# A change to a kernel

A Trainium2 kernel in raw Bass. Each change is traced through the code before it is run; then its result is given, and at the end why.

## The inputs

From the reference program:

~~~python
D_MODEL = 1024
BATCH = 1
SEQ = 256
DEPTH = 1
N_HEADS = 8
HEAD_DIM = 64
ATTN_WIDTH = N_HEADS * HEAD_DIM
ROPE_THETA = 10000.0
MOBA_BLOCK = 256
MOBA_TOPK = 3
Q_CHUNK = 64
SSM_GROUP_SIZE = 16
SSM_GROUPS = 32
SSM_WIDTH = SSM_GROUPS * SSM_GROUP_SIZE
SSM_STATE = 64
DT_MIN = 0.001
DT_MAX = 0.1
IN_WIDTH = SSM_WIDTH + 3 * ATTN_WIDTH + 2 * D_MODEL
N_EXPERTS = 32
TOP_K = 4
D_FF = D_MODEL
SWIGLU_ALPHA = 1.702
SWIGLU_LIMIT = 7.0
MOE_BLOCK = 128
NORM_EPS = 1e-6
NEG_INF = -1e30
DEPTH_2 = 4
N_MIXERS = 3
N_CONV_LAYERS = (DEPTH_2 + 2) // 3
N_POOL_LAYERS = (DEPTH_2 + 1) // 3
N_ATTN_LAYERS = DEPTH_2 // 3
CONV_WIDTH = 3
POOL_WINDOWS = (2, 4, 8, 16)
N_POOL_GROUPS = len(POOL_WINDOWS)
POOL_GROUP_CH = D_MODEL // N_POOL_GROUPS
HEAD_DIM_2 = 128
N_HEADS_2 = D_MODEL // (2 * HEAD_DIM_2)
Q_BLOCK = 128
NUM_BUCKETS = 32
MAX_DISTANCE = 128
D_FF_2 = ((8 * D_MODEL // 3 + 255) // 256) * 256
EPS = 1e-6
_drawn_inputs = setup_inputs
def setup_inputs(seed=0):
    out = dict(first_inputs(seed))
    for name, value in second_inputs(seed + 1).items():
        if name != "x":
            out[name + "_2"] = value
    return out
def setup_inputs(seed=0):
    import zlib
    import numpy as np
    out = dict(_drawn_inputs(seed))
    spreads = {}
    factors = {'ssm_lam_re': 8.0, 'b_gate': 8.0, 'b_up': 8.0, 'b_down': 8.0, 'lambda_k1_2': 8.0}
    for name, (base, spread) in spreads.items():
        noise = np.random.default_rng([zlib.crc32(name.encode()), seed]).standard_normal(out[name].shape)
        drawn = base * np.exp(spread * noise) if base else spread * noise
        out[name] = jnp.asarray(drawn.astype(out[name].dtype))
    for name, factor in factors.items():
        out[name] = (out[name] * factor).astype(out[name].dtype)
    return out
~~~

## The kernel

This version passes the check below. Parts that the changes do not touch are left out, as marked.

~~~python
from contextlib import ExitStack
import numpy as np
import concourse.bass as bass
from concourse import mybir
ALU = mybir.AluOpType
ACT = mybir.ActivationFunctionType
AX_X = mybir.AxisListType.X
F32 = mybir.dt.float32
F32R = mybir.dt.float32r
I32 = mybir.dt.int32
P = 128
T = 256
TT = T // P
D = 1024
KC = D // P
SSM_W = 512
SC = SSM_W // P
GROUPS, STATE, GCH = 32, 64, 16
ST = GROUPS * STATE // P
HEADS, HD = 8, 64
E, TOPK, F = 32, 4, 1024
CAP = 64
HALF = 512
EXTRA = T * TOPK // CAP
BLOCKS = E + EXTRA + 1
# ... lines 26 to 33 left out
HEADS2, HD2 = 4, 128
# ... lines 35 to 38 left out
PADW = 16
PIECE = 16 * P
SLOTS = 12
PRE_SLOTS = 8
RAW = 6
AHEAD = 4
EARLY = 1
EXPERT_PIECES = 12
# ... lines 47 to 53 stand in the diff
class Columns:
    def __init__(self):
        self.n, self.at = 0, {}
    def add(self, name, width):
        self.at[name] = (self.n, width)
        self.n += width
PAR = Columns()
for _name, _w in (("c", KC), ("ada_b", 6 * KC), ("norm_g", 4 * KC), ("lam_re", ST), ("lam_im", ST), ("log_dt", ST),
                  ("b_re", SC * P), ("b_im", SC * P), ("c_re", ST * 32), ("c_im", ST * 32), ("ssm_d", SC),
                  ("router_w", KC * E), ("router_b", E),
                  ("norm_g2", LAYERS * 4 * KC), ("conv_w", 2 * 3 * KC), ("pool_scale", KC), ("lambdas", 4),
# ... lines 65 to 73 stand in the diff
    t = np.arange(T)
    out = np.zeros((TT, P, len(POOL_WINDOWS), T), np.float32)
# ... lines 76 to 87 left out
def constants():
    out = np.zeros((P, CON.n), np.float32)
    def put(name, value):
        at, w = CON.at[name]
# ... lines 92 to 96 left out
    rotate = np.zeros((P, P))
# ... lines 98 to 105 left out
    put("inv_freq", np.tile(freq, P // half)[:, None])
    put("eps", np.full((P, 1), EPS))
    put("slot", np.tile(np.arange(CAP), (P, 1)))
    put("block", np.tile(np.arange(BLOCKS), (P, 1)))
    b = t5_bucket(np.arange(-(T - 1), T))
    put("one_hot", np.tile(np.eye(E), (4, 1)))
# ... lines 112 to 114 left out
class Chain:
    def __init__(self, engine, sem):
        self.engine, self.sem, self.n, self.before = engine, sem, 0, 0
    def __call__(self, instruction):
        self.n += 1
        instruction.then_inc(self.sem, 1)
        self.engine.wait_ge(self.sem, self.before + self.n)
ADA_FIRST = 4
# ... lines 123 to 127 left out
    order = ada[:2 * ADA_FIRST] + [("w_in", t) for t in range(8)]
# ... lines 129 to 134 left out
PRE = order_ahead_of_experts()
FRONT_SPLITS = ("y_a", 0, 1, 2, "y_s", 3, 4, "h0", 5, "h1", 6)
N_PRE = len(PRE)
GATES_AT = 2 * ADA_FIRST + 8
ATTN_AT = GATES_AT + HEADS + 2 * ADA_HEADS
# ... lines 140 to 153 stand in the diff
RESULTS = 2 * LAYERS + 1
def result_signals():
    table, n = [[("out_done", i + 1) for i in range(4)]], 4
    for layer in range(LAYERS):
        first, end = LAYER_AT[layer], LAYER_AT[layer] + MIXER_PIECES[layer]
# ... lines 159 to 172 left out
GAIN_ROW = [k + (k > POOL_RESULT) for k in range(RESULTS)]
GAIN_ROW[POOL_RESULT] += 1
POOL_ROW = POOL_RESULT
# ... lines 176 to 184 left out
def build(nc, io):
    with ExitStack() as ctx:
        sems = {}
        def sem(name):
            if name not in sems:
                sems[name] = ctx.enter_context(nc.semaphore(name))
            return sems[name]
        def sb(name, shape, dt=F32):
            return ctx.enter_context(nc.sbuf_tensor(name, shape, dt))
        with nc.sbuf_tensor("ring", [P, SLOTS, PIECE], F32) as ring:
            pass
        ring_parts = sb("ring_parts", [P, SLOTS, PIECE], F32R)
        with nc.sbuf_tensor("x", [P, KC, T], F32) as x:
            pass
        x_parts = sb("x_parts", [P, KC * T], F32R)
        h = sb("h", [P, KC, T])
        par = sb("par", [P, PAR.n])
        con = sb("con", [P, CON.n])
        with nc.sbuf_tensor("front_rows", [P, PIECE], F32) as front_rows:
            pass
        pos_i = sb("pos_i", [P, T], I32)
        diagonal = sb("diagonal", [P, 4, P])
        rstd = sb("rstd", [P, T])
        rstd_x = sb("rstd_x", [P, T])
        lnv = sb("lnv", [P, T])
        line = sb("line", [HEADS2, 2 * T])
        ada = sb("ada", [P, 6, KC])
        cond_e = sb("cond_e", [P, KC])
        cond = sb("cond", [P, KC])
        ada_sum = sb("ada_sum", [P, 4 * P])
        coef = sb("coef", [P, 4, KC])
        etab = sb("etab", [P, BLOCKS], I32)
        basetab = sb("basetab", [P, BLOCKS])
        starts = sb("starts", [P, E], I32)
        nblk = sb("nblk", [P, 2], I32)
        lam2 = sb("lam2", [P, 2])
        lam_e = sb("lam_e", [P, 2])
        lam = sb("lam", [P, 1])
        subln = sb("subln", [P, 2])
        with nc.sbuf_tensor("arena", [P, ARENA], F32) as arena:
# ... lines 225 to 230 stand in the diff
        def shaped(v, dims):
# ... lines 232 to 236 left out
        def view(at, *dims):
            return shaped(arena[:, at:at + int(np.prod(dims))], dims)
        def parts(at, *dims):
            return shaped(arena_parts[:, at:at + int(np.prod(dims))], dims)
        def pa(name, *dims):
            at, w = PAR.at[name]
            return shaped(par[:, at:at + w], dims)
        def co(name):
            at, w = CON.at[name]
            return con[:, at:at + w]
        def across(v, n):
            return v.unsqueeze(2).broadcast_to([v.shape[0], v.shape[1], n])
        def along(v, n):
            return v.unsqueeze(1).broadcast_to([v.shape[0], n, v.shape[1]])
        mixed = view(0, KC, T)
        squares = view(2048, KC, T)
        ident, ones = co("ident"), co("ones")
        s_wre, s_wim, s_tmp, s_re = (view(n * 1024, 4, T) for n in range(4))
# ... lines 255 to 262 left out
        (ssm_dt, ssm_th, ssm_k, ssm_sa, ssm_ca, ssm_sin, ssm_cos, ssm_ar, ssm_r, lb_re, lb_im, f_re, f_im, ssm_den, ssm_a,
         ssm_b, pw_re, pw_im, pw_a, pw_b) = (view(10240 + n * ST, ST) for n in range(20))
        ssm_rad = view(16144, ST)
        ph_re = ring[:, 8:10, :].rearrange("p a (b t) -> p (a b) t", t=T)
        ph_im = ring[:, 10:12, :].rearrange("p a (b t) -> p (a b) t", t=T)
# ... lines 268 to 298 stand in the diff
        gains = view(2048, 2, D)
        gains_t = ada_sum[:, 0:3 * P]
        mix = shaped(h[:].rearrange("p k t -> p (k t)"), (TT, D))
        unused, unused_x = ada_sum[:], view(15872, D)
        spread_t = lnv[:].rearrange("p (t i) -> p t i", i=P)
        sum_sq, part_sq, rstd_ln, rstd_out, x_sq, x_ln, rstd_t = (
            stats[:, a:b] for a, b in ((0, 4), (4, 6), (6, 8), (8, 10), (10, 12), (12, 14), (14, 16)))
        h2 = (shaped(x_parts[:], (KC, T)), parts(4096, KC, T))
        up = view(6144, KC, T + 2 * PADW)
        cacc = view(8448, KC, T)
        cacc2 = (parts(10496, KC, T), parts(8448, KC, T))
        stage = view(12544, 3, 2, T)
        win = view(12288, TT, len(POOL_WINDOWS), T)
        pooled = (parts(8192, KC, T), parts(10240, KC, T))
# ... lines 313 to 322 left out
        f_g, f_s, f_u = (view(6144 + 512 * n, 2, T) for n in range(3))
        f_a = view(7680, 2, T)
        f_parts = tuple(parts(8192 + 1024 * n, 2, 2, T) for n in range(2))
        psum = ctx.enter_context(nc.psum_tensor("psum", [P, 8, 512], F32))
        def halves(b, n=1):
            return psum[:, b:b + n, :].rearrange("p a (m t) -> p (a m) t", t=T)
        y_a_parts = (parts(4096, SC, T), parts(5120, SC, T))
        y_s_parts = (parts(3072, SC, T), parts(8192, SC, T))
        h_parts = ((parts(12288, 4, T), parts(13312, 4, T)), (parts(10240, 4, T), parts(11264, 4, T)))
# ... lines 332 to 348 stand in the diff
        def low_part(engine, n):
            s = n % RAW
            return engine.tensor_tensor(ring_parts[:, s, :], ring[:, s, :], ring_parts[:, RAW + s, :], ALU.subtract)
        late = sem("late_pieces_read")
        def wide(half):
            return slice(HALF * half, HALF * half + HALF)
# ... lines 355 to 360 left out
        def row(name, index):
            return io[name][bass.ds(index, 1), :, :].rearrange("a p n -> (a p) n")
        block = ctx.enter_context(nc.Block())
        @block.sync
        def _(sp):
            sp.dma_start(con[:, 0:CON_HEAD], io["con"][:, 0:CON_HEAD]).then_inc(sem("con_in"), 16)
            sp.dma_start(par[:, 0:PAR_HEAD], io["par"][:, 0:PAR_HEAD]).then_inc(sem("par_in"), 16)
            for n, (name, t) in enumerate(PRE):
                if n >= PRE_SLOTS:
                    sp.wait_ge(pieces, n + 1 - PRE_SLOTS)
                sp.dma_start(ring[:, n % PRE_SLOTS, :], io[name][t]).then_inc(full[n % PRE_SLOTS], 16)
                if n == 1:
                    sp.dma_start(x[:], io["x"][:]).then_inc(sem("x_in"), 16)
                if n == 2 * ADA_FIRST:
                    sp.dma_start(con[:, CON_HEAD:], io["con"][:, CON_HEAD:]).then_inc(sem("rest_in"), 16)
                    sp.dma_start(par[:, PAR_HEAD:], io["par"][:, PAR_HEAD:]).then_inc(sem("rest_in"), 16)
                    sp.dma_start(pos_i[:], io["pos"][:]).then_inc(sem("rest_in"), 16)
            sp.wait_ge(sem("phases_read"), 1)
            last_use = [(i, i % PRE_SLOTS) for i in range(N_PRE - PRE_SLOTS, N_PRE)]
            last_use += [(ATTN_AT + 2 + i, PRE_SLOTS + i % 4) for i in (3, 4, 5, 6)]
# ... lines 381 to 416 stand in the diff
                sp.dma_start(ring[:, n % RAW, :], io[name][t]).then_inc(late_full[n % RAW], 16)
            for layer in range(LAYERS):
# ... lines 419 to 424 left out
                with sp.Fori(1, FFN_TRIPS) as i:
                    for t in range(FFN_HEAD, FFN_HEAD + FFN_BODY):
                        sp.wait_ge(late, i * FFN_BODY + (n + t + 1 - RAW))
                        sp.dma_start(ring[:, (n + t) % RAW, :], row("w_ffn", i * FFN_BODY + (t0 + t))
                                     ).then_inc(late_full[(n + t) % RAW], 16)
                for t in range(FFN_PIECES - FFN_TAIL, FFN_PIECES):
                    load_late(n + t, "w_ffn", t0 + t)
            for i, (t, half) in enumerate(REGIONS):
                sp.wait_ge(sem("out_ready"), i + 1)
                cols = slice(4 * half, 4 * half + 4)
                sp.dma_start(io["out"][:, cols, tok(t)], x[:, cols, tok(t)]).then_inc(sem("out_written"), 16)
            sp.wait_ge(sem("out_written"), 4 * 16)
        @block.tensor
        def _(pe):
# ... lines 439 to 461 left out
            def next_slot():
                slot = at["piece"] % PRE_SLOTS
# ... lines 464 to 469 left out
            def conditioning(bank, fill=0):
                for half in range(2):
                    slot = next_slot()
# ... lines 473 to 492 left out
            def pair(src, ready=None):
# ... lines 494 to 498 left out
                slot = next_slot()
# ... lines 500 to 541 left out
            def rotate(n):
# ... lines 543 to 545 left out
                src = q_a if n < SC // 2 else k_a
# ... lines 547 to 552 left out
            for half in range(2):
                slot = next_slot()
# ... lines 555 to 593 left out
            def gates_of(head, ahead=()):
                pe.wait_ge(sem("pair_read"), 8 + head)
                slot = next_slot()
# ... lines 597 to 709 left out
            pe.wait_ge(sem("rstd_ready"), 3)
# ... lines 711 to 974 left out
                pe.wait_ge(sem("qk_read"), 8)
# ... lines 976 to 1107 left out
        def _(act):
            go = nc.scalar.activation
            step = Chain(act, sem("act_steps"))
            at = {"norm": 0, "pair": 0, "late_pair": 0, "x": 0}
            def rstd_of(b, dst=rstd):
                at["norm"] += 1
                act.wait_ge(sem("norm_sums"), at["norm"])
                if 1 < at["norm"] <= 4:
                    act.wait_ge(sem("rstd_used"), at["norm"] - 1)
                step(go(lnv[:], psum[:, b, 0:T], ACT.Ln, bias=co("eps"), scale=1.0 / D))
                go(dst[:], lnv[:], ACT.Exp, scale=-0.5).then_inc(sem("rstd_ready"), 1)
            def squares_of(src, waits=None):
                if at["norm"] >= 1:
                    act.wait_ge(sem("norm_sums"), at["norm"])
                for n in range(4):
                    if waits is not None:
                        act.wait_ge(waits[0], waits[1] + 2 * n + 2)
                    cols = slice(2 * n, 2 * n + 2)
                    go(squares[:, cols, :], src[:, cols, :], ACT.Square).then_inc(sem("squares_ready"), 1)
            def x_squares():
                at["x"] += 1
# ... lines 1129 to 1136 stand in the diff
            go(ssm_cos, ssm_ca, ACT.Sin).then_inc(sem("ssm_turn"), 1)
            act.wait_ge(sem("x_in"), 16)
# ... lines 1139 to 1142 left out
            def conditioning_copy(n, bank, piece):
                act.wait_ge(pieces, piece + 2)
                if n >= 2:
                    act.wait_ge(sem("ada_summed"), n - 1)
                go(ada_parts[n % 2], psum[:, bank, :], ACT.Copy).then_inc(sem("ada_copied"), 1)
# ... lines 1148 to 1151 left out
            def shift(norm, row_):
                for c in range(KC):
                    act.wait_ge(sem("h_scaled"), norm * KC + c + 1)
                    go(h[:, c, :], h[:, c, :], ACT.Identity, bias=ada[:, row_, c:c + 1]).then_inc(sem("h_ready"), 1)
# ... lines 1156 to 1159 left out
                    go(squared, halves(at["pair"] % 2), ACT.Square, scale=scale).then_inc(sem("squares_ready"), 1)
                go(dst, halves(at["pair"] % 2), fn, scale=scale).then_inc(sem("pair_read"), 1)
# ... lines 1162 to 1180 left out
            def softmax_exp(head):
# ... lines 1182 to 1184 left out
                for t, m in ((0, P), (1, 2 * P)):
                    last = go(probs[:, t * P:t * P + m], psum[:, 7, t * P:t * P + m], ACT.Exp, bias=sng[:, t:t + 1],
                              scale=HD ** -0.5, accum_out=ssum[:, t:t + 1])
# ... lines 1188 to 1194 left out
            def columns_out(head):
                if head >= 0:
                    act.wait_ge(sem("ada_summed"), ADA_FIRST + head + 1)
                    at_ = 4 * (ADA_FIRST + head)
                    go(ada[:].rearrange("p a c -> p (a c)")[:, at_:at_ + 4], psum[:, 1, 0:4], ACT.Copy).then_inc(sem("ada_read"), 1)
            for head in range(HEADS):
                softmax_exp(head)
                act.wait_ge(pieces, gates_at(head) + 1)
                go(gates[:, 2 * head:2 * head + 2, :], halves(0), ACT.Tanh, scale=0.5).then_inc(sem("pair_read"), 1)
                probs_out(head)
                columns_out(head - 1)
                if head % 2:
                    act.wait_ge(sem("attn_done"), head + 1)
                    go(y_a[:, head // 2, :], psum[:, 6, 0:T], ACT.Copy).then_inc(sem("attn_read"), 1)
                conditioning_copy(ADA_FIRST + head, 1, gates_at(head) + 1)
            columns_out(HEADS - 1)
            def input_high(dst, src):
                go(dst, src, ACT.Copy).then_inc(sem("front_high"), 1)
            def piece_high(i):
                n = ATTN_AT + 2 + i
                act.wait_ge(full[n % PRE_SLOTS], 16 * (n // PRE_SLOTS + 1))
                if i >= 4:
                    act.wait_ge(pieces, n - 4 + 1)
# ... lines 1218 to 1224 stand in the diff
                for which in range(2):
                    act.dma_start(bias_raw[side(half), which, :],
                                  io["bias"][:, which * F + half * HALF:which * F + (half + 1) * HALF]
# ... lines 1228 to 1230 left out
            piece_high(1)
# ... lines 1232 to 1238 stand in the diff
            piece_high(3)
# ... lines 1240 to 1248 left out
            for i in range(4):
                pair_out(mixed[:, 2 * i:2 * i + 2, :], n, scale=1.0 / 8, squared=squares[:, 2 * i:2 * i + 2, :])
                n += 1
                if i == 1:
                    act.wait_ge(sem("bias_in"), 4 * 16)
                    for at_ in (E, 3 * E):
                        go(high[at_:at_ + E], bias_raw[at_:at_ + E], ACT.Copy).then_inc(sem("bias_split"), 1)
                    for at_ in (0, 2 * E):
                        go(bias[at_:at_ + E], bias_raw[at_:at_ + E], ACT.Copy).then_inc(sem("bias_split"), 1)
# ... lines 1258 to 1272 left out
            act.dma_start(b_down[0:E, :], io["bias"][0:E, 2 * F:3 * F]).then_inc(sem("b_down_in"), 16)
# ... lines 1274 to 1294 left out
            def load_gain(row):
                if row >= RESULTS + 1:
                    return
                act.dma_start(gains[:, (row + 1) % 2, :], bass.AP(gain_dram, gain_block(row) * D, [[0, P], [1, D]])
                              ).then_inc(sem(f"gain_in{row % 2}"), 16)
# ... lines 1300 to 1303 left out
            act.dma_start(gain_dram.ap()[0:rows, :], gains_t[:, 0:P]).then_inc(sem("gain_out"), 16)
            for i in range(2):
                act.dma_start(gain_dram.ap()[rows + i * KC:rows + (i + 1) * KC, :], gains_t[0:KC, (i + 1) * P:(i + 2) * P]
                              ).then_inc(sem("gain_out"), 16)
# ... lines 1308 to 1328 left out
            def late_first(n, i=None):
# ... lines 1330 to 1335 left out
                act.wait_ge(late_full[s], arrived if i is None else i * 16 + arrived)
                if n < RAW:
                    act.wait_ge(pieces, blocks * EXPERT_PIECES + (N_PRE + n + 1 - RAW))
                else:
# ... lines 1340 to 1348 stand in the diff
            expert_result(final)
            load_gain(1)
            at["result"] = at["x_norm"] = at["turned"] = 0
            def result_norm(bank, which=range(4)):
# ... lines 1353 to 1355 left out
                for i, (t, half) in enumerate(regions_of(k)):
# ... lines 1357 to 1365 left out
                    else:
                        step(go(rstd_ln[:, t:t + 1], sum_sq[:, 2 * t + 1:2 * t + 2], ACT.Ln, bias=part_sq[:, t:t + 1],
                                scale=1.0 / D))
# ... lines 1369 to 1382 left out
            def next_input(scales, bank, spread):
# ... lines 1384 to 1399 left out
                if at["turned"] == 1:
                    late_first(EARLY + 1)
                at["spread"] = at.get("spread", 0) + 1
                act.wait_ge(sem("rstd_spread"), at["spread"])
                go(rstd_x[:], psum[:, spread, 0:T], ACT.Copy).then_inc(sem("rstd_x_ready"), 1)
            result_norm(0)
            for layer in range(LAYERS):
                n = LAYER_AT[layer]
                if layer in (0, 3):
# ... lines 1409 to 1412 left out
                    for j in range(4):
                        for i in range(3):
                            late_first(n + 3 * j + i + AHEAD)
                        for c in (2 * j, 2 * j + 1):
                            act.wait_ge(sem("conv_ready"), (0 if layer == 0 else KC) + c + 1)
                            go(cacc2[0][:, c, :], cacc[:, c, :], ACT.Copy).then_inc(sem("cacc_high"), 1)
# ... lines 1419 to 1422 left out
                elif layer == POOL_LAYER:
                    x_square(0)
                    step(go(x_ln[:, 0:1], x_sq[:, 0:1], ACT.Ln, bias=co("eps"), scale=1.0 / D))
                    go(rstd_t[:, 0:1], x_ln[:, 0:1], ACT.Exp, scale=-0.5).then_inc(sem("x_rstd_first"), 1)
# ... lines 1427 to 1441 left out
                else:
# ... lines 1443 to 1449 left out
                    for t in range(TT):
                        for half in range(2):
                            go(v2[:, t, half * 512:(half + 1) * 512], psum[:, 2 * t + half, :], ACT.Copy,
                               scale=rstd_t[:, t:t + 1]).then_inc(sem("v2_read"), 1)
                    def scores_exp(i):
                        act.wait_ge(sem("max2_ready"), i + 1)
                        for s in range(2):
                            last = go(p2[i % 2][:, s, :], halves(SCORE_BANKS[i % 3])[:, s, :], ACT.Exp,
                                      bias=ng2[:, i % 2, s:s + 1], accum_out=sm2[:, i % 2, s:s + 1])
# ... lines 1459 to 1508 left out
                    act.wait_ge(sem("f_g_ready"), i)
# ... lines 1510 to 1547 left out
        @block.gpsimd
        def _(pool):
            pool.wait_ge(sem("bias_split"), 2)
            for at_ in (E, 3 * E):
                nc.gpsimd.tensor_tensor(bias[at_:at_ + E], bias_raw[at_:at_ + E], high[at_:at_ + E], ALU.subtract
# ... lines 1553 to 1569 stand in the diff
            step = Chain(dve, sem("dve_steps"))
            at = {"norm": 0}
            def tt(out, a, b, op):
                return v.tensor_tensor(out, a, b, op)
            def ts(out, a, s1, s2, op0, op1=ALU.bypass):
                return v.tensor_scalar(out, a, s1, s2, op0, op1)
            def stt(out, a, s, b, op0, op1):
                return v.scalar_tensor_tensor(out=out, in0=a, scalar=s, in1=b, op0=op0, op1=op1)
            def sine_args(angle, sin_arg, cos_arg, tmp):
                step(ts(tmp, angle, 1.0 / (2 * PI), ROUND, ALU.mult, ALU.add))
                step(ts(tmp, tmp, ROUND, None, ALU.subtract))
                step(stt(sin_arg, tmp, -TWO_PI_HI, angle, ALU.mult, ALU.add))
                step(stt(sin_arg, tmp, -TWO_PI_LO, sin_arg, ALU.mult, ALU.add))
                step(ts(cos_arg, sin_arg, PI / 2, None, ALU.add))
                step(ts(tmp, cos_arg, PI, 2 * PI, ALU.is_gt, ALU.mult))
                step(tt(cos_arg, cos_arg, tmp, ALU.subtract))
# ... lines 1586 to 1596 stand in the diff
            dve.wait_ge(sem("ssm_turn"), 1)
            step(tt(lb_re, ssm_rad, ssm_cos, ALU.mult))
            step(tt(lb_im, ssm_rad, ssm_sin, ALU.mult))
            step(ts(lb_re, lb_re, 1.0, None, ALU.subtract))
            step(tt(ssm_den, pa("lam_re"), pa("lam_re"), ALU.mult))
# ... lines 1602 to 1638 left out
            ada_b, first = pa("ada_b"), 4 * ADA_FIRST
# ... lines 1640 to 1643 left out
            def add_to_x(src, scales):
                at["norm"] += 1
                dve.wait_ge(sem("rstd_ready"), at["norm"])
                dve.wait_ge(sem("pair_read"), 8 + HEADS + 4)
                def add(c):
                    if c == KC - 1:
                        dve.wait_ge(sem("rstd_used"), at["norm"])
                    else:
                        dve.wait_ge(sem("added"), c + 1)
                    tt(x[:, c, :], x[:, c, :], src[:, c, :], ALU.add).then_inc(sem("x_ready"), 1)
                for c in range(KC):
                    last = stt(src[:, c, :], src[:, c, :], scales[:, c:c + 1], rstd[:], ALU.mult, ALU.mult)
                    if c == KC - 1:
                        last.then_inc(sem("rstd_used"), 1)
                    else:
                        last.then_inc(sem("added"), 1)
# ... lines 1660 to 1664 left out
            def to_h(scales, ready, dst=None):
                at["norm"] += 1
                dve.wait_ge(sem("rstd_ready"), at["norm"])
                for c in range(KC):
                    stt(h[:, c, :] if dst is None else dst(c), x[:, c, :], scales[:, c:c + 1], rstd[:], ALU.mult, ALU.mult
                        ).then_inc(ready, 1)
                at[ready.name] = at.get(ready.name, 0) + KC
                dve.wait_ge(ready, at[ready.name])
                dve.sem_inc(sem("rstd_used"), 1)
# ... lines 1674 to 1676 left out
            lv = pa("lambdas")
# ... lines 1678 to 1729 left out
            v.tensor_copy(mask_parts[:, P:2 * P], co("causal"))
            turned = view(15616, 2, T)
            for n in range(SC):
                src = (q_a if n < SC // 2 else k_a)[:, 2 * (n % 2):2 * (n % 2) + 2, :]
# ... lines 1734 to 1793 left out
            dve.sem_inc(sem("phases_read"), 1)
# ... lines 1795 to 1801 stand in the diff
                tt(dst, src, high_, ALU.subtract).then_inc(sem("front_low"), 1)
# ... lines 1803 to 1807 left out
            def merge_attention(i):
                dve.wait_ge(pieces, ATTN_AT + 2 * i + 1)
                stt(h[:, 4 * i:4 * i + 4, :], gates[:, KC + 4 * i:KC + 4 * i + 4, :], 1.0, halves(2 + 2 * i, 2),
                    ALU.add, ALU.mult).then_inc(sem("merged"), 1)
# ... lines 1812 to 1818 stand in the diff
            merge_attention(1)
            piece_low(3)
            piece_low(4)
            for i in range(2):
                dve.wait_ge(pieces, ATTN_AT + 3 + i + 1)
# ... lines 1824 to 1868 left out
                    last = v.tensor_copy(picked_r[side(half), side(half)], co("one_hot")[side(half), chosen].broadcast_to([CAP, CAP]))
# ... lines 1870 to 1950 left out
            def add_result(bank, which=range(4)):
                k = at["result"]
                row = GAIN_ROW[k]
# ... lines 1954 to 1957 left out
                for i, (t, half) in enumerate(regions_of(k)):
                    if i not in which:
                        continue
                    src = psum[:, bank + 2 * t + half, :]
# ... lines 1962 to 1987 left out
                dve.wait_ge(sem("rstd_x_ready"), at["spread"])
            for n in range(EARLY):
                late_second(n)
            for layer in range(LAYERS):
# ... lines 1992 to 2007 left out
                elif layer == 2:
                    next_input(g2[:, 4 * layer, :], 4)
                    factor()
                    for i in range(8):
                        late_second(n + i + AHEAD)
                        dve.wait_ge(late, n + i + 1)
                        stt((q2, k2)[i // 4][:, 2 * (i % 4):2 * (i % 4) + 2, :], halves(i % 2), HD2 ** -0.5 if i < 4 else 1.0,
                            along(rstd_x[:], 2), ALU.mult, ALU.mult).then_inc(sem("qk_read"), 1)
                    for i in range(8, 12):
                        late_second(n + i + AHEAD)
                    def scores_max(i):
                        dve.wait_ge(sem("scores2_done"), i + 1)
                        step(v.tensor_reduce(mx2[:, i % 2, :], halves(SCORE_BANKS[i % 3]), AX_X, ALU.max))
# ... lines 2021 to 2058 left out
                else:
# ... lines 2060 to 2069 left out
                    for j in range(4):
                        for i in range(3):
# ... lines 2072 to 2075 left out
                                late_second(6)
                                late_second(7)
                            else:
                                late_second(n + 3 * j + i + AHEAD)
                            dve.wait_ge(late, n + 3 * j + i + 1)
                            tt(stage[:, i, :, :], halves((3 * j + i) % 2), along(rstd_x[:], 2), ALU.mult
                               ).then_inc(sem("stage_read"), 1)
                            if i == 1 and j >= 1:
                                conv_second(j - 1)
                        dve.wait_ge(sem("stage_read"), c0 * 12 + 3 * j + 3)
                        step(tt(up[:, 2 * j:2 * j + 2, PADW:PADW + T], stage[:, 0, :, :], stage[:, 1, :, :], ALU.mult))
                        two = range(2 * j, 2 * j + 2)
                        for tap, shift_ in ((1, 0), (0, -1), (2, 1)):
                            for c in two:
                                src = up[:, c, PADW + shift_:PADW + shift_ + T]
# ... lines 2091 to 2095 left out
                        for c in two:
                            tt(cacc[:, c, :], cacc[:, c, :], stage[:, 2, c % 2, :], ALU.mult).then_inc(sem("conv_ready"), 1)
# ... lines 2098 to 2108 left out
                factor()
                n += MIXER_PIECES[layer]
                it = layer * FC2
                def gate_pair(count, i, buf):
                    dve.wait_ge(late, count)
                    tt(f_g, halves(4 + buf), along(rstd_x[:], 2), ALU.mult).then_inc(sem("f_g_ready"), 1)
                def up_pair(count, i, buf):
                    dve.wait_ge(late, count)
                    tt(f_u, halves(6 + buf), along(rstd_x[:], 2), ALU.mult).then_inc(sem("f_u_ready"), 1)
                    dve.wait_ge(sem("f_u_ready"), i)
                    dve.wait_ge(sem("f_s_ready"), i)
                    tt(f_a, f_s, f_u, ALU.mult).then_inc(sem("f_ready"), 1)
                def hidden_second(i, buf):
                    dve.wait_ge(sem("f_high"), i)
                    tt(f_parts[1][:, buf, :, :], f_a, f_parts[0][:, buf, :, :], ALU.subtract).then_inc(sem("f_low"), 1)
# ... lines 2124 to 2142 left out
                if layer == POOL_LAYER - 1:
# ... lines 2144 to 2147 left out
                    scale = gains[:, (POOL_ROW + 1) % 2, :].rearrange("p (a c) -> p a c", c=P)
# ... lines 2149 to 2178 left out
def kernel(**inputs):
# ... lines 2180 to 2185 left out
        at, w = PAR.at[name]
# ... lines 2187 to 2193 left out
    for name in ("b_re", "b_im"):
        out = np.zeros((4, 2, GCH, SC, 2, STATE), np.float32)
        src = a["ssm_" + name][0].reshape(SC, 4, 2, STATE, GCH)
# ... lines 2197 to 2199 left out
    for name in ("c_re", "c_im"):
        out = np.zeros((2, STATE, ST, 2, GCH), np.float32)
        src = a["ssm_" + name][0].reshape(ST, 2, GCH, STATE)
# ... lines 2203 to 2208 left out
    arrays["bias"] = np.tile(np.concatenate([a[n][0] for n in ("b_gate", "b_up", "b_down")], 1), (2, 1))
# ... lines 2210 to 2225 left out
    for name, src in (("w_attn", "w_attn_branch"), ("w_glu", "ssm_w_glu"), ("w_ssm", "w_ssm_branch"), ("w_out", "w_out")):
        arrays[name] = pieces_by_column(a[src][0])
    w_exp = np.empty((E, EXPERT_PIECES, P, PIECE), np.float32)
    for name, at in (("w_gate", GATE_AT), ("w_up", UP_AT)):
# ... lines 2230 to 2246 left out
    order = []
# ... lines 2248 to 2266 left out
~~~

## The check

Each version is built for the chip and then run in the instruction-level simulator with its race detector on. The run must end, and the outputs must be finite and agree with the reference within bounds. A version can fail by a data race, a semaphore race, a deadlock, NaN or inf, wrong values, a read of memory that it has not written, or a refusal by the build. The simulator fills memory that was never written with NaN and refuses most reads of bytes that still belong to an earlier tile.

## Change 1, to the kernel above

~~~diff
--- before.py
+++ after.py
@@ -47,7 +47,7 @@
 FFN_PIECES = 3 * FC2
 PI = float(np.pi)
 ROUND = 1.5 * 2.0 ** 23
-ARENA = 17300
+ARENA = 17306
 TWO_PI_HI = 6.28125
 TWO_PI_LO = 2 * PI - TWO_PI_HI
 PI_IN = 3.1415925
@@ -65,9 +65,9 @@
                   ("subln", 2), ("rel_bias", HEADS2)):
     PAR.add(_name, _w)
 CON = Columns()
-for _name, _w in (("ident", P), ("ones", P), ("inv_freq", 1), ("eps", 1), ("group_sum", 1),
-                  ("before", P), ("rotate", P), ("causal", P), ("flip", P), ("slot", CAP), ("block", BLOCKS),
-                  ("bucket", 2 * T - 1), ("one_hot", E)):
+for _name, _w in (("ident", P), ("ones", P), ("eps", 1), ("group_sum", 1),
+                  ("before", P), ("flip", P), ("slot", CAP), ("block", BLOCKS), ("one_hot", E),
+                  ("rotate", P), ("causal", P), ("bucket", 2 * T - 1), ("inv_freq", 1)):
     CON.add(_name, _w)
 PAR_HEAD, CON_HEAD = PAR.at["b_re"][0], CON.at["before"][0]
 def window_scales():
@@ -140,14 +140,16 @@
 def gates_at(head):
     return GATES_AT + head + 2 * min(head, ADA_HEADS)
 GATE_AT, UP_AT, DOWN_AT = (0, 4), (2, 6), 8
-STAGED = 6
+STAGED = 8
+PAIR_PIECES = 2 * EXPERT_PIECES
+EXPERT_PAIRS = (E - 2) // 2
 EXPERT_ORDER = (0, 4, 1, 5, 2, 6, 3, 7, 8, 9, 10, 11)
 GATE_DONE, UP_DONE = 4, 8
 MIXER_PIECES = (16, 1, 16, 16)
 FFN_HEAD, FFN_BODY, FFN_TRIPS, FFN_TAIL = 5, 6, (FC2 - 3) // 2, 4
 LAYER_AT = [sum(MIXER_PIECES[:i]) + i * FFN_PIECES for i in range(LAYERS)]
 N_LATE = sum(MIXER_PIECES) + LAYERS * FFN_PIECES
-assert EXPERT_PIECES == SLOTS and FFN_BODY == RAW and EXPERT_PIECES == 2 * RAW and FFN_HEAD + FFN_BODY * FFN_TRIPS == FFN_PIECES - FFN_TAIL
+assert EXPERT_PIECES == SLOTS and FFN_BODY == RAW and PAIR_PIECES % STAGED == 0 and E == 2 * EXPERT_PAIRS + 2 and FFN_HEAD + FFN_BODY * FFN_TRIPS == FFN_PIECES - FFN_TAIL
 MIXER_H, FFN_H = (0, 0, 3, 5), (1, 2, 4, 6)
 REGIONS = ((0, 0), (0, 1), (1, 0), (1, 1))
 BY_HALF = ((0, 0), (1, 0), (0, 1), (1, 1))
@@ -225,6 +227,8 @@
             pass
         arena_parts = sb("arena_parts", [P, ARENA], F32R)
         stats = sb("stats", [P, 16])
+        with nc.sbuf_tensor("mask_rows", [P, 2 * P], F32) as mask_rows:
+            pass
         mask_parts = sb("mask_parts", [P, 2 * P], F32R)
         line_dram = nc.dram_tensor("line_scratch", [HEADS2, 2 * T], F32, kind="Internal")
         gain_dram = nc.dram_tensor("gain_scratch", [(4 * LAYERS + 2) * KC, P], F32, kind="Internal")
@@ -268,31 +272,31 @@
         bias_raw = view(14336, 2, HALF)
         bias = parts(4096, 2, HALF)
         strips = view(15104, T)
-        b_down = view(3 * F, F)
+        b_down = view(8192, F)
         high = parts(8192, 2, HALF)
         h_tok = view(6144, TT, D)
         y_tok = view(8192, HALF)
-        g_tok = view(12800, HALF)
-        hg = view(8704, 4, 2, CAP)
-        act_t = view(9216, 4, 2, CAP)
+        g_tok = view(13568, HALF)
+        act_t = view(8704, 4, 2, CAP)
+        hg = view(9216, 4, 2, CAP)
         sel_t = view(9728, T)
-        wts_t = view(12288, T)
-        act_e, e_s, e_u, e_g = (view(13312 + n * HALF, HALF) for n in range(4))
-        sel = view(15360, TT, CAP)
-        picked_r = parts(15488, P)
-        sel_w = view(15616, TT, P)
-        posm = view(16256, TT, E)
-        wts = view(16320, TT, E)
-        lg = view(16384, TT, E)
-        msk = view(16448, TT, E)
-        eqm = view(16512, TT, E)
-        cum = view(16576, TT, E)
-        top = view(16640, TT, 8)
-        nv1, need, wsum_t, wrec = (view(16656 + 2 * n, TT) for n in range(4))
-        cnt, extra, start, end_, exc = (view(16664 + n * E, E) for n in range(5))
-        owner = view(16824, BLOCKS)
-        ahead = view(16824 + BLOCKS, BLOCKS)
-        ended = view(13312, BLOCKS, E)
+        wts_t = view(9728, T)
+        act_e, e_s, e_u, e_g = (view(14080 + n * HALF, HALF) for n in range(4))
+        sel = view(16128, TT, CAP)
+        picked_r = parts(16256, P)
+        sel_w = view(16384, TT, P)
+        posm = view(16640, TT, E)
+        wts = view(16704, TT, E)
+        lg = view(16768, TT, E)
+        msk = view(16832, TT, E)
+        eqm = view(16896, TT, E)
+        cum = view(16960, TT, E)
+        top = view(17024, TT, 8)
+        nv1, need, wsum_t, wrec = (view(17040 + 2 * n, TT) for n in range(4))
+        cnt, extra, start, end_, exc = (view(17048 + n * E, E) for n in range(5))
+        owner = view(17208, BLOCKS)
+        ahead = view(17208 + BLOCKS, BLOCKS)
+        ended = view(14080, BLOCKS, E)
         ada_parts = (ada_sum[:], diagonal[:].rearrange("p a i -> p (a i)"))
         spare = diagonal[:].rearrange("p a i -> p (a i)").rearrange("p (m t) -> p m t", t=T)
         x_t = view(0, TT, D)
@@ -332,17 +336,22 @@
         def front_piece(i):
             slot = (ATTN_AT + 2 + i) % PRE_SLOTS
             return ring_parts[:, PRE_SLOTS + i % 4, :], ring_parts[:, slot, :], ring[:, slot, :]
-        ssm_at = PAR.at["b_re"][0]
+        ssm_at, dead_at = PAR.at["b_re"][0], CON.at["rotate"][0]
         staging = ((par[:, ssm_at:ssm_at + PIECE],),
-                   (view(10240, PIECE),),
-                   (view(5120, PIECE // 2), view(2048, PIECE // 2)),
+                   (view(11520, PIECE),),
+                   (view(5120, PIECE // 2), con[:, dead_at:dead_at + 3 * T], mask_rows[:]),
                    (x[:].rearrange("p k t -> p (k t)"),),
+                   (view(2048, PIECE),),
                    (h[:].rearrange("p k t -> p (k t)"),),
-                   (front_rows[:],))
+                   (front_rows[:],),
+                   (view(9984, 3 * HALF), ada_sum[:]))
+        assert len(staging) == STAGED
         staged_in = [sem(f"staged_in{s}") for s in range(STAGED)]
         full = [sem(f"weights_in{s}") for s in range(SLOTS)]
         late_full = staged_in
-        staged_total = [16 * 2 * (E - 1) * len(buffers) for buffers in staging]
+        staged_last = [max(n for n in range(EXPERT_PIECES) if (EXPERT_PAIRS * PAIR_PIECES + n) % STAGED == s) for s in range(STAGED)]
+        staged_total = [16 * len(buffers) * ((EXPERT_PAIRS * PAIR_PIECES + n) // STAGED + 1)
+                        for buffers, n in zip(staging, staged_last)]
         pieces = sem("pieces_read")
         late_high, late_low = sem("late_weights_high"), sem("late_weights_low")
         fills_before = [sum(n % PRE_SLOTS == s for n in range(N_PRE)) for s in range(SLOTS)]
@@ -381,36 +390,39 @@
             for i, n in sorted(last_use):
                 sp.wait_ge(pieces, i + 1)
                 sp.dma_start(ring[:, n, :], io["w_exp"][EXPERT_ORDER[n]]).then_inc(full[n], 16)
-            def stage_piece(e, n):
+            def stage_piece(n, pair=0):
                 at_ = 0
+                expert, slot = 1 + n // EXPERT_PIECES, n % EXPERT_PIECES
                 for part in staging[n % STAGED]:
                     width = part.shape[1]
-                    sp.dma_start(part, row("w_exp", e * EXPERT_PIECES + EXPERT_ORDER[n])[:, at_:at_ + width]
-                                 ).then_inc(staged_in[n % STAGED], 16)
+                    sp.dma_start(part, row("w_exp", pair * PAIR_PIECES + (expert * EXPERT_PIECES + EXPERT_ORDER[slot])
+                                           )[:, at_:at_ + width]).then_inc(staged_in[n % STAGED], 16)
                     at_ += width
-            stage_piece(1, 0)
-            stage_piece(1, 1)
+            def copied(n, pair=0):
+                expert, slot = 1 + n // EXPERT_PIECES, n % EXPERT_PIECES
+                sp.wait_ge(full[slot], pair * 32 + 16 * (expert + fills_before[slot] + 1))
+            stage_piece(0)
+            stage_piece(1)
             sp.wait_ge(sem("norm_sums"), 3)
-            stage_piece(1, 2)
+            stage_piece(2)
             sp.wait_ge(sem("tokens_turned"), 3)
             sp.wait_ge(sem("line_out"), 16)
-            for n in range(3, STAGED):
-                stage_piece(1, n)
-            with sp.Fori(1, E - 1) as e:
-                for n in range(STAGED):
-                    sp.wait_ge(full[n], e * 16 + 16 * (fills_before[n] + 1))
-                    stage_piece(e, n + STAGED)
-                for n in range(STAGED):
-                    sp.wait_ge(full[n + STAGED], e * 16 + 16 * (fills_before[n + STAGED] + 1))
-                    stage_piece(e + 1, n)
-            for n in range(STAGED):
-                sp.wait_ge(full[n], (E - 1) * 16 + 16 * (fills_before[n] + 1))
-                stage_piece(E - 1, n + STAGED)
+            for n in range(3, STAGED - 1):
+                stage_piece(n)
+            sp.wait_ge(sem("gain_out"), 3 * 16)
+            stage_piece(STAGED - 1)
+            with sp.Fori(0, EXPERT_PAIRS) as pair:
+                for n in range(PAIR_PIECES):
+                    copied(n, pair)
+                    stage_piece(n + STAGED, pair)
+            for n in range(EXPERT_PIECES - STAGED):
+                copied(EXPERT_PAIRS * PAIR_PIECES + n)
+                stage_piece(EXPERT_PAIRS * PAIR_PIECES + n + STAGED)
             sp.wait_ge(sem("tables"), 2)
             blocks = sp.value_load(nblk[0:1, 0:1], min_val=E, max_val=E + EXTRA)
             def load_late(n, name, t):
                 if n < RAW:
-                    sp.wait_ge(full[n + STAGED], (E - 1) * 16 + 16 * (fills_before[n + STAGED] + 1))
+                    copied(EXPERT_PAIRS * PAIR_PIECES + staged_last[n])
                     sp.wait_ge(pieces, blocks * EXPERT_PIECES + (N_PRE + n + 1 - EXPERT_PIECES))
                 else:
                     sp.wait_ge(late, n + 1 - RAW)
@@ -1129,8 +1141,8 @@
                 squares_of(x, (sem("x_ready"), KC * (at["x"] - 1)))
             act.preload_act_table_set("exp_and_others")
             act.wait_ge(sem("par_in"), 16)
-            go(cond_e[:], pa("c"), ACT.Exp, scale=-1.0).then_inc(sem("cond_exp"), 1)
-            go(ssm_dt, pa("log_dt"), ACT.Exp).then_inc(sem("dt_ready"), 1)
+            go(cond_e[:], pa("c"), ACT.Exp, scale=-1.0).then_inc(sem("cond_exps"), 1)
+            go(ssm_dt, pa("log_dt"), ACT.Exp).then_inc(sem("cond_exps"), 1)
             act.wait_ge(sem("ssm_angles"), 1)
             go(ssm_rad, ssm_ar, ACT.Exp)
             go(ssm_sin, ssm_sa, ACT.Sin)
@@ -1218,7 +1230,7 @@
                 high_, _, raw = front_piece(i)
                 go(high_, raw, ACT.Copy).then_inc(sem("front_high"), 1)
             act.wait_ge(sem("gelu_arg"), 1)
-            go(s_wim, s_wre, ACT.Tanh, scale=float(np.sqrt(2.0 / np.pi))).then_inc(sem("gelu_tanh"), 1)
+            go(s_wim, s_wre, ACT.Tanh, scale=float(np.sqrt(2.0 / np.pi))).then_inc(sem("tanh_ready"), 1)
             act.wait_ge(sem("attn_read"), SC)
             input_high(y_a_parts[0], y_a)
             for half in range(2):
@@ -1232,7 +1244,7 @@
             piece_high(2)
             act.wait_ge(pieces, ATTN_AT + 2)
             act.wait_ge(sem("gelu_ready"), 1)
-            go(s_wre, halves(0, 2), ACT.Tanh, scale=0.25).then_inc(sem("glu_tanh"), 1)
+            go(s_wre, halves(0, 2), ACT.Tanh, scale=0.25).then_inc(sem("tanh_ready"), 1)
             act.preload_act_table_set("natural_log_exp_and_others")
             act.wait_ge(sem("y_s_ready"), 1)
             input_high(y_s_parts[0], y_s)
@@ -1340,9 +1352,9 @@
                     act.wait_ge(late, read if i is None else i * FFN_BODY + read)
                 go(ring_parts[:, RAW + s, :], ring[:, s, :], ACT.Copy).then_inc(late_high, 1)
             act.wait_ge(sem("gain_out"), 3 * 16)
-            load_gain(0)
             expert_gate(final)
             expert_turned(final)
+            load_gain(0)
             act.preload_act_table_set("natural_log_exp_and_others")
             for n in range(EARLY):
                 late_first(n)
@@ -1553,17 +1565,24 @@
                                         ).then_inc(sem("bias_ready"), 1)
             pool.wait_ge(sem("tables"), 1)
             pool.wait_ge(sem("sel_ready"), 2)
-            with pool.Fori(1, E) as e:
-                first = pool.value_load(starts[0:1, bass.ds(e, 1)], min_val=1, max_val=BLOCKS)
-                for n in range(EXPERT_PIECES):
+            def move_pieces(expert, first, pair=0):
+                for slot in range(EXPERT_PIECES):
+                    n = (expert - 1) * EXPERT_PIECES + slot
                     buffers = staging[n % STAGED]
-                    pool.wait_ge(staged_in[n % STAGED], e * (32 * len(buffers)) - (16 * len(buffers) if n < STAGED else 0))
-                    pool.wait_ge(pieces, first * EXPERT_PIECES + (N_PRE + n + 1 - EXPERT_PIECES))
+                    pool.wait_ge(staged_in[n % STAGED], pair * (16 * len(buffers) * (PAIR_PIECES // STAGED))
+                                 + 16 * len(buffers) * (n // STAGED + 1))
+                    pool.wait_ge(pieces, first * EXPERT_PIECES + (N_PRE + slot + 1 - EXPERT_PIECES))
                     at_ = 0
                     for part in buffers:
                         width = part.shape[1]
-                        nc.gpsimd.tensor_copy(ring[:, n, at_:at_ + width], part).then_inc(full[n], 16 * width // PIECE)
+                        nc.gpsimd.tensor_copy(ring[:, slot, at_:at_ + width], part).then_inc(full[slot], 16 * width // PIECE)
                         at_ += width
+            with pool.Fori(0, EXPERT_PAIRS) as pair:
+                for expert in (1, 2):
+                    first = pool.value_load(starts[0:1, bass.ds(pair * 2 + expert, 1)], min_val=1, max_val=BLOCKS)
+                    move_pieces(expert, first, pair)
+            first = pool.value_load(starts[0:1, E - 1:E], min_val=1, max_val=BLOCKS)
+            move_pieces(E - 1, first)
         @block.vector
         def _(dve):
             v = nc.vector
@@ -1586,11 +1605,11 @@
                 step(ts(sin_arg, sin_arg, PI_IN, -PI_IN, ALU.min, ALU.max))
                 return ts(cos_arg, cos_arg, PI_IN, -PI_IN, ALU.min, ALU.max)
             dve.wait_ge(sem("par_in"), 16)
-            dve.wait_ge(sem("cond_exp"), 1)
+            dve.wait_ge(sem("cond_exps"), 1)
             step(ts(cond_e[:], cond_e[:], 1.0, None, ALU.add))
             step(v.reciprocal(cond_e[:], cond_e[:]))
             tt(cond[:], pa("c"), cond_e[:], ALU.mult).then_inc(sem("cond_ready"), 1)
-            dve.wait_ge(sem("dt_ready"), 1)
+            dve.wait_ge(sem("cond_exps"), 2)
             step(tt(ssm_ar, pa("lam_re"), ssm_dt, ALU.mult))
             step(tt(ssm_th, pa("lam_im"), ssm_dt, ALU.mult))
             sine_args(ssm_th, ssm_sa, ssm_ca, ssm_k).then_inc(sem("ssm_angles"), 1)
@@ -1795,7 +1814,7 @@
             step(tt(s_wre, y_s, y_s, ALU.mult))
             step(ts(s_wre, s_wre, 0.044715, 1.0, ALU.mult, ALU.add))
             tt(s_wre, s_wre, y_s, ALU.mult).then_inc(sem("gelu_arg"), 1)
-            dve.wait_ge(sem("gelu_tanh"), 1)
+            dve.wait_ge(sem("tanh_ready"), 1)
             stt(y_s, s_wim, 1.0, y_s, ALU.add, ALU.mult).then_inc(sem("gelu_ready"), 1)
             def low(name, dst, src, high_):
                 dve.wait_ge(sem("front_high"), FRONT_SPLITS.index(name) + 1)
@@ -1812,7 +1831,7 @@
             merge_attention(0)
             piece_low(1)
             piece_low(2)
-            dve.wait_ge(sem("glu_tanh"), 1)
+            dve.wait_ge(sem("tanh_ready"), 2)
             dve.wait_ge(sem("gelu_ready"), 1)
             stt(y_s, s_wre, 1.0, y_s, ALU.add, ALU.mult).then_inc(sem("y_s_ready"), 1)
             low("y_s", y_s_parts[1], y_s, y_s_parts[0])
~~~

### Trace

1. The diff in order.
- `ARENA` goes from 17300 to 17306.
- `CON` is reordered so that rotate, causal, bucket and inv_freq come last. inv_freq leaves the `con_in` head.
- `STAGED` becomes 8, and `PAIR_PIECES` and `EXPERT_PAIRS` are new.
- `mask_rows` is an alias ahead of `mask_parts`.
- The expert-phase views move: b_down, g_tok, hg/act_t, wts_t, act_e.., the routing tables and ended.
- `staging` has eight entries, and `staged_last` and `staged_total` change.
- The SP staging loop and the Pool copy loop now run over pairs of experts.
- `cond_exp`/`dt_ready` become `cond_exps`; `gelu_tanh`/`glu_tanh` become `tanh_ready`.
- `load_gain(0)` moves behind `expert_turned(final)`.

2. Constants. E = 32 gives EXPERT_PAIRS = 15, PAIR_PIECES = 24, 24 % 8 = 0 and 2*15+2 = 32, so the asserts hold. Experts 1..31 are 15 pairs plus one.

3. Do SP's rows match Pool's order?
- Preloads n = 0..7 are expert 1, slots 0..7.
- In the loop, n = 0 stages n = 8 (expert 1, slot 8) and n = 23 stages n = 31 (expert 3, slot 7). Row is `pair*24 + 36 + order`.
- At pair 14 the last staged expert is 28+3 = 31.
- The tail takes n = 360..363 and stages 368..371: expert 1+30 = 31, slots 8..11.

All 372 pieces are staged once each.

4. Buffer reuse. `copied(n, pair)` waits `full[slot] >= pair*32 + 16*(expert + fills_before + 1)`. Preload and expert 0 give 16*(fills+1), and each expert adds 16. Pair 0, n = 0: expert 1, 16*(fills+2), the value after Pool's copy. Pair 7, n = 13: 224 + 16*(2+fills+1), which is expert 16. Partial increments are 8+6+2 for widths 1024, 768, 256 and 12+4 for 1536, 512; both sum to 16. A refill therefore follows every part's copy.

5. Pool's wait on `staged_in`. Each buffer has 3 fills per pair: `pair*16*L*3 + 16*L*(n//8+1)`. Pair 0, n = 8: 32L, the second fill. Pair 14, n = 23: 672L+48L = 720L, fill 45. Last expert, n = 360: 16L*46; n = 371: 16L*47. One fill of a buffer is in flight at a time, so counts of neighbouring fills do not mix. The Trainium skill warns that an intermediate DMA count says nothing about which bytes have landed; every wait here takes the full total.

6. Hand-over to the late weights. `staged_last` is 8, 9, 10, 11, 4, 5, 6, 7. `staged_total` is 16L*47 for s < 4 and 16L*46 otherwise, matching step 5. `load_late` for n < 6 first waits for the copy of that buffer's last piece, so Pool's last wait on `staged_in[n]` precedes the new increments. The definition of `arrived` lies in left-out lines.

7. Space. Ring 98304, x and h 16384, par 2670 columns = 10680, con 1427 columns = 5708, front block 8192, ada_sum 2048, mask 1024, arena 69224, small tensors about 1004: 212568 bytes. The Trainium skill gives about 208 KiB usable, 212992. Rounding tensors to 32 bytes adds about 232, still below. The top view ends at 17208+49+49 = 17306 = ARENA.

8. Staging 1 at 11520..13568 covers parts of both `h_parts` pairs. `last_use` ends with N_PRE-1, so SP has seen `pieces >= N_PRE` before `stage_piece(0)`. The w_out pieces that read h_parts are finished, which settles the overlap.

9. Staging 2 writes con from rotate for 3*T = 768 columns: 128+128+511+1, exact. Mask and rotate are front attention, which precedes norm_sums 3. Could bucket still be read for `line` after norm_sums 3? SP waits `line_out` only after `stage_piece(2)`. The line computation is left out, so nothing printed shows a later read. This stays the loosest spot.

10. inv_freq now arrives with `rest_in`. It multiplies positions from `pos_i`, which arrive under the same semaphore. The use is left out; a wait for the positions' full total would cover both.

11. Staging 4 at 2048..4096 covers squares and the later gains. Squares end with norm_sums 3, waited earlier. `load_gain(0)` writes 3072..4096; it now follows `expert_turned(final)`. A final block's turned activations need gate and up, slots 0..7, so slot 4's copy from this buffer precedes it. Staging 7 takes ada_sum after `gain_out >= 48`, once gains_t has gone out, and 9984..11520 meets neither sel_t nor staging 1.

12. b_down at 8192 meets `high`. b_down uses partitions 0..31; `high` uses E:2E and 3E:4E, that is 32..63 and 96..127, so they are disjoint. y_tok and act_t overlap b_down, while hg has been moved out to 9216. act_t follows block 0's gate matmuls, and matmuls complete in order per the Trainium skill, so b_down's product is safe if PE issues it earlier. That line is left out.

13. wts_t now equals sel_t at 9728..9984. Both come from transposes; the swap is safe if the bias product comes before sel_t's first write. The order is left out. No printed line makes both live at once.

14. ended, 14080..15648, now covers strips at 15104. The tiled one_hot suggests strips holds router logits per partition strip. Tables come from counts of chosen experts, which depend on those logits, so the write would come later. bias_raw overlapped ended already in its first plane, and the readers take both planes in one instruction.

15. unused_x, 15872..16896, now covers sel and sel_w. Could it be written while PE still scatters? `result_norm(0)` covers all four regions, whose signals are `out_done` 1..4, before `next_input` on ACT. If unused_x is ACT's square output, as the name suggests, sel_w has been read.

16. Merged semaphores. Both increments of `cond_exps` are ACT instructions in a strict FIFO: 1 after cond_e, 2 after ssm_dt. For `tanh_ready` the second tanh waits `gelu_ready`, which follows DVE's wait for 1. Two names go and two staged_in names come, so the count is unchanged.

17. Forecast. The pair arithmetic, totals and bytes agree at first, middle and last trips. The riskiest new access is staging 2's fill over the bucket columns and mask_rows; the printed order is `sp.wait_ge(sem("norm_sums"), 3)` in front of it, with the line matmul unseen. wts_t on sel_t is second. No printed line shows a fault, so a pass is forecast with some doubt.

Verdict before the run: it passes the check (chance of passing: 69 in 100).

### Result

The version passed the check. It also gave the right result on a Trainium2 chip.

## Why change 1 passed

A near version failed with a data race:

~~~text
RaceCondition: Single-core race (core 0)
WRITE(small_rows) without proper synchronization with prior op WRITE(front_rows) that updates staged_in6 to 16, but this WRITE only waited on staged_in6 >= 0. Both are SDMA packets (numbered per (queue, engine) ring, over the whole run, in the order their producers registered them): prior is packets on HWDGE queue of SP (qSPDynamicHW) engines 0,1,2,3,4,5,6,7,8,9,10,11,12,13,14,15 (#75 on engine 0); current is packets on HWDGE queue of SP (qSPDynamicHW) engines 0,1,2,3,4,5,6,7,8,9,10,11,12,13,14,15 (#76 on engine 0): same ring (engine 0), but no packet from #75 up to (not including) #76 carries [cut]
[cut]
~~~

From that version to this one (the hunks that bear on the fault; 10 others are left out):

~~~diff
--- before.py
+++ after.py
@@ -205,10 +205,10 @@
         with nc.sbuf_tensor("front_rows", [P, PIECE], F32) as front_rows:
             pass
-        with nc.sbuf_tensor("pos_i", [P, T], I32) as pos_i:
-            pass
-        small_rows = sb("small_rows", [P, PIECE])
-        diagonal = small_rows[:, T:T + 4 * P].rearrange("p (a i) -> p a i", i=P)
-        rstd, rstd_x, lnv = (small_rows[:, 768 + n * T:768 + (n + 1) * T] for n in range(3))
-        line = small_rows[0:HEADS2, 1536:1536 + 2 * T]
+        pos_i = sb("pos_i", [P, T], I32)
+        diagonal = sb("diagonal", [P, 4, P])
+        rstd = sb("rstd", [P, T])
+        rstd_x = sb("rstd_x", [P, T])
+        lnv = sb("lnv", [P, T])
+        line = sb("line", [HEADS2, 2 * T])
         ada = sb("ada", [P, 6, KC])
         cond_e = sb("cond_e", [P, KC])
@@ -339,5 +339,5 @@
         ssm_at, dead_at = PAR.at["b_re"][0], CON.at["rotate"][0]
         staging = ((par[:, ssm_at:ssm_at + PIECE],),
-                   (view(10240, PIECE),),
+                   (view(11520, PIECE),),
                    (view(5120, PIECE // 2), con[:, dead_at:dead_at + 3 * T], mask_rows[:]),
                    (x[:].rearrange("p k t -> p (k t)"),),
@@ -345,5 +345,5 @@
                    (h[:].rearrange("p k t -> p (k t)"),),
                    (front_rows[:],),
-                   (small_rows[:],))
+                   (view(9984, 3 * HALF), ada_sum[:]))
         assert len(staging) == STAGED
         staged_in = [sem(f"staged_in{s}") for s in range(STAGED)]
@@ -408,6 +408,8 @@
             sp.wait_ge(sem("tokens_turned"), 3)
             sp.wait_ge(sem("line_out"), 16)
-            for n in range(3, STAGED):
+            for n in range(3, STAGED - 1):
                 stage_piece(n)
+            sp.wait_ge(sem("gain_out"), 3 * 16)
+            stage_piece(STAGED - 1)
             with sp.Fori(0, EXPERT_PAIRS) as pair:
                 for n in range(PAIR_PIECES):
~~~

The easiest place to break was a staging buffer laid over bytes already in use. `front_rows` is opened under `with ...: pass`, so the tensors allocated next take its bytes. In this version `pos_i`, `diagonal`, `rstd`, `rstd_x`, `lnv` and `line` need 1024+2048+1024+1024+1024+2048 = 8192 bytes per partition, exactly one piece.

The near version put one live `small_rows` tensor there and named it as staging 7, while staging 6 was still `front_rows`: two names for the same 8192 bytes. SP issued stage 6 and then stage 7 with no wait between them. The message names that pair: the write of `small_rows` waited only on `staged_in6 >= 0`. A wait on `staged_in6` alone would only have ordered the overwrite of piece 6.

Here staging 7 is `(view(9984, 3 * HALF), ada_sum[:])`. Staging 1 moved from 10240 to 11520, so 9984..11520 is free of it, and `ada_sum` is a separate tensor, filled after `sp.wait_ge(sem("gain_out"), 3 * 16)`. No two of the eight buffers share bytes.

The rule comes from the code's allocation idiom and the message; the DMA page of the Trainium skill adds that two DMAs on one queue are not ordered by it.

The trace in hindsight. Steps 3 to 6 recount correctly: 372 pieces, waits of 720L and fill 47, and totals of 47 and 46 fills. Step 7's 212568 bytes also recounts, counting the front block once. Step 11 came nearest the deciding place, with 9984..11520 and `gain_out`, but no step asked which tensors lie under `front_rows`, the point of the near version's fault. Steps 8, 10, 12, 13 and 15, and the activation order in 11, rested partly on left-out lines. Steps 9 and 14 left the last reads of bucket and strips to inference. The simulator's pass settles the doubts in 9, 10, 12 and 13 for its race check; the chip run shows only a right result.

To carry over. When a change adds a staging buffer in a kernel that opens tensors under `with ...: pass`, work out which later tensors take those bytes and check that no two buffers in flight share them under different names.
